# A change to a kernel

A Trainium2 kernel in raw Bass. Each change is traced through the code before it is run; then its result is given, and at the end why.

## The inputs

From the reference program:

~~~python
D_MODEL = 1024
BATCH = 1
SEQ = 256
DEPTH = 2
N_A_LAYERS = DEPTH // 2
N_B_LAYERS = DEPTH - N_A_LAYERS
A_CHUNK = 128
A_GROUPS = 8
A_WIDTH = 2 * D_MODEL
A_GROUP_DIM = A_WIDTH // A_GROUPS
B_HEADS = 16
B_HEAD_DIM = D_MODEL // B_HEADS
B_BLOCK = 256
B_TOPK = 3
B_QCHUNK = 32
N_EXPERTS = 64
TOP_K = 8
N_GROUPS = 8
TOPK_GROUPS = 4
EXPERT_DIM = 256
SHARED_DIM = 256
ROUTED_SCALE = 2.5
MOE_ROW_BLOCK = 128
RMS_EPS = 1e-6
LN_EPS = 1e-5
NEG_INF = -1e30
POOL_GROUPS = 4
POOL_GROUP_DIM = 128
POOL_WIDTH = POOL_GROUPS * POOL_GROUP_DIM
POOL_WINDOWS = (2, 4, 8, 16)
LRU_HEADS = 10
LRU_HEAD_DIM = 128
LRU_WIDTH = LRU_HEADS * LRU_HEAD_DIM
CONV_WIDTH = 4
LRU_C = 8.0
D_FF = 2816
EPS = 1e-6
IN_WIDTH = POOL_WIDTH + 2 * LRU_WIDTH + 2 * D_MODEL
_drawn_inputs = setup_inputs
def setup_inputs(seed=0):
    out = dict(first_inputs(seed))
    for name, value in second_inputs(seed + 1).items():
        if name != "x":
            out[name + "_2"] = value
    return out
def setup_inputs(seed=0):
    import zlib
    import numpy as np
    out = dict(_drawn_inputs(seed))
    spreads = {}
    factors = {'norm_mix': 8.0,
     'norm_ffn': 2.809,
     'a_b_in': 8.0,
     'a_ln_g': 8.0,
     'a_ln_b': 8.0,
     'a_b_s': 8.0,
     'kv_norm': 8.0,
     'kv_ada_b': 8.0,
     'norm_ffn1_2': 4.689,
     'norm_mix_2': 3.841,
     'pool_b_2': 54.765,
     'conv_b_2': 3.251,
     'lru_b_a_2': 48.228,
     'lru_b_x_2': 24.067,
     'norm_ffn2_2': 5.632,
     'final_norm_2': 8.777}
    for name, (base, spread) in spreads.items():
        noise = np.random.default_rng([zlib.crc32(name.encode()), seed]).standard_normal(out[name].shape)
        drawn = base * np.exp(spread * noise) if base else spread * noise
        out[name] = __import__('jax').numpy.asarray(drawn.astype(out[name].dtype))
    for name, factor in factors.items():
        out[name] = (out[name] * factor).astype(out[name].dtype)
    return out
~~~

## The kernel

This version passes the check below. Parts that the changes do not touch are left out, as marked.

~~~python
import math
from contextlib import ExitStack
import concourse.bass as bass
from concourse import mybir
F32 = mybir.dt.float32
F32R = mybir.dt.float32r
U32 = mybir.dt.uint32
ALU = mybir.AluOpType
ACT = mybir.ActivationFunctionType
AX = mybir.AxisListType
P = 128
D = 1024
K = D // P
S = 256
TT = S // P
W = 256
# ... lines 17 to 22 left out
HEADS = 16
DH = 64
PAIRS = HEADS // 2
KEYS = 3 * P
SLOTS = 64
OVER = 32
# ... lines 29 to 48 left out
VECTORS = [0, 1, 2, 3, 4, 6, 7, 12, 13, 8, 9, 10, 5, 11]
FILLS = {"ada_first": (0, 2), "ada_gm": (2, 3), "ada_ffn": (3, 5)}
GAINED = ["gm", "at"]
HALF = 512
# ... lines 53 to 57 left out
UPDATES = ["gm", "moe0", "at", "moe1", "fin", "ffn1_0", "mix_0", "ffn2_0", "ffn1_1", "mix_1", "ffn2_1"]
NORMS = ["in"] + UPDATES
TURNED = [n for n in range(len(NORMS)) if NORMS[n] not in ("moe1", "ffn2_1")]
def moe_pairs():
    base = [("base", e) for e in range(E)]
    over = [("over", j) for j in range(OVER)]
# ... lines 64 to 90 left out
        self.at = {}
    def book(self, what, key, count=1):
        self.at[what, key] = self.n.get(what, 0)
        self.n[what] = self.at[what, key] + count
    def own(self, bk, key, count=1):
        self.book(bk, key, count)
        self.book("own" + bk, key, count)
    def pair(self, key, count, own=True):
# ... lines 99 to 102 left out
        for bk in "GUBM":
            self.own(bk, "norm_" + NORMS[n])
    def row(self, key):
        for bk in "MB":
# ... lines 107 to 127 left out
        key = f"moe{m}"
# ... lines 129 to 155 left out
        for part in ("gp", "gl", "yp", "yl"):
            b.book("Y", f"{part}_{l}")
        for bk in "GUBM":
# ... lines 159 to 175 left out
def build(nc, A, out):
    b = book_all()
    with ExitStack() as ctx:
# ... lines 179 to 183 left out
        def over(name, home, at, shape, dt=F32):
            return nc.alloc_sbuf_tensor_at(name, shape, dt, offset=place[home] + 4 * at)
        def sem(name):
            return ctx.enter_context(nc.semaphore(name))
# ... lines 188 to 190 left out
        h_hi = sb("h_hi", [P, K, S], F32R)
        h_lo = sb("h_lo", [P, K, S], F32R)
# ... lines 193 to 196 left out
        arena = sb("arena", [P, 16448])
# ... lines 198 to 208 left out
        before = sb("before", [P, P])
# ... lines 210 to 223 left out
        coef = sb("coef", [P, 5, K])
# ... lines 225 to 238 left out
        bank = {
            "Y": ctx.enter_context(nc.psum_tensor("Y", [P, TT, D], F32)),
            "G": ctx.enter_context(nc.psum_tensor("G", [P, 2, S], F32)),
            "U": ctx.enter_context(nc.psum_tensor("U", [P, 2, S], F32)),
            "B": ctx.enter_context(nc.psum_tensor("B", [P, 2, S], F32)),
            "M": ctx.enter_context(nc.psum_tensor("M", [P, 2, S], F32)),
        }
        Y = bank["Y"]
        def area(at, *dims):
            n = 1
            for d in dims:
                n *= d
            v = arena[:, at:at + n]
            names = "abcd"[:len(dims)]
            if len(dims) == 1:
                return v
            return v.rearrange(f"p ({' '.join(names)}) -> p {' '.join(names)}", **dict(zip(names, dims)))
# ... lines 256 to 283 left out
        moe_bias, moe_row = area(1024, D), area(2048, D)
        xr_hi = over("xr_hi", "h", 0, [P, TT, K, P], F32R)
        xr_lo = over("xr_lo", "arena", 14336, [P, TT, K, P], F32R)
        gathered = [over("gathered0", "h_hi", 0, [P, K, S]), over("gathered1", "h_lo", 0, [P, K, S])]
        assert place["part_hi"] == place["ring"] + 4 * RING * UNIT
        assert place["part_lo"] == place["part_hi"] + 4 * SPLIT * UNIT
        wide = over("wide", "ring", 0, [P, RING + 2 * SPLIT, UNIT])
        select = rows_hi[:].rearrange("p b c s -> p b (c s)").rearrange("p b (t n) -> p b t n", t=TT)
        turned_select = rows_lo[:].rearrange("p b c s -> p (b c) s")
        y_hi = over("y_hi", "arena", 4096, [P, D], F32R)
        y_lo = over("y_lo", "arena", 4096 + D, [P, D], F32R)
        spare = area(6144, 4, UNIT)
        qt_ = area(0, K, S)
        kt_ = area(2048, K, S)
# ... lines 298 to 303 stand in the diff
        spans = (slice(0, P), slice(P, KEYS))
        raw_scores = Y[:].rearrange("p t (h n) -> p (t h) n", n=HALF)
        u_lru = area(0, LH, PADC + S)
        vconv = area(2592, LH, S)
        gl = area(5152, LH, S)
        ra = area(7712, LH, S)
        ia = area(10272, LH, S)
        tl = arena[:, 0:LH * S].rearrange("p (a b) -> p a b", a=LH)
        pl0 = area(12832, 4, PADP + S)
        pl1 = area(7712, 4, PADP + S)
        pl2 = area(10272, 4, PADP + S)
        gpool = h[:].rearrange("p k s -> p (k s)").rearrange("p (t d) -> p t d", t=TT)
        glru = area(13888, TT, D)
        wa = area(13888, LH, P)
        wx = area(15168, LH, P)
        poolw = sb("poolw", [P, 4, P])
        late_row = poolw[:].rearrange("p a n -> p (a n)")
        mixed = area(12832, 4, S)
# ... lines 322 to 327 stand in the diff
        rms = stat[:, 58:60]
        def ring_pairs(m):
            r0 = (b.at["unit", f"moe{m}"] + 3 + FIRST) % RING
# ... lines 331 to 337 left out
        def quarter(v, j):
            return v[:, j // 2, (j % 2) * HALF:(j % 2 + 1) * HALF]
# ... lines 340 to 353 left out
        coef_ready = sem("coef_ready")
# ... lines 355 to 358 left out
        filled = {n: sem("filled" + n) for n in "GUBM"}
        drained = {n: sem("drained" + n) for n in "YGUBM"}
# ... lines 361 to 367 left out
        out_done = sem("out_done")
        consts = sem("consts")
        pool_step = sem("pool_step")
# ... lines 371 to 376 stand in the diff
        taken_ready = sem("taken_ready")
        pick_ready = sem("pick_ready")
        row_list = sem("row_list")
# ... lines 380 to 394 left out
        scores_ready = sem("scores_ready")
        scores_read = sem("scores_read")
# ... lines 397 to 412 left out
        def pair_bank(f):
            return "GU"[f % 2]
        order = arrivals()
        def arrival(n, turn=0):
            at = order.index(("unit", n)) if n < GM_UNITS else n + FIRST
            return at % RING, turn * (16 * PER_TURN // RING) + 16 * (at // RING + 1)
        def wait_done(eng, n, turn=0):
            eng.wait_ge(unit_done, turn * PER_TURN + (n + 1))
        def wait_full(eng, bk, key, i=0):
            eng.wait_ge(filled[bk], i + (b.at["own" + bk, key] + 1))
        def wait_pair_full(eng, key, f):
            wait_full(eng, pair_bank(f), key, f // 2)
        def wait_drained(eng, bk, key, i=0):
            eng.wait_ge(drained[bk], i + (b.at[bk, key] + 1))
        def wait_pair_drained(eng, key, f):
            wait_drained(eng, pair_bank(f), key, f // 2)
        def wait_free(eng, bk, key, i=0):
            n = i + b.at[bk, key]
            if not (isinstance(n, int) and n == 0):
                eng.wait_ge(drained[bk], n)
        def wait_pair_free(eng, key, f):
            wait_free(eng, pair_bank(f), key, f // 2)
        xv = A["x"][0].rearrange("(t p) d -> p t d", p=P)
        gm = [(ws, A["a_w_s"][0].rearrange("g t s -> t g s")),
# ... lines 437 to 448 left out
        for at, name in ((2, "norm_ffn"), (5, "norm_ffn1_2"), (7, "norm_mix_2"), (9, "norm_ffn2_2")):
# ... lines 450 to 475 left out
        def _(eng):
# ... lines 477 to 500 left out
            def load(src, wide, n=None, turn=0):
# ... lines 502 to 513 left out
                dst = ring[:, slot, :]
# ... lines 515 to 518 left out
            def swiglu(groups, gate, up, down, gate0=None, up0=None, down0=None):
                part = {"gate": (gate, K), "up": (up, K), "down": (down, 2)}
# ... lines 521 to 621 left out
        def _(eng):
# ... lines 623 to 630 left out
            for t in range(TT):
                part = mask[:, spans[t]]
# ... lines 633 to 676 left out
        def _(eng):
            rounded = [0]
            def next_hi(count=1, turn=0):
                for _ in range(count):
                    n = rounded[0]
                    rounded[0] += 1
                    if n >= b.n["unit"]:
                        continue
                    slot, landing = arrival(n, turn)
                    eng.wait_ge(landed[slot], landing)
                    if n >= SPLIT:
                        eng.wait_ge(unit_done, turn * PER_TURN + (n - SPLIT + 1))
                    eng.activation(part_hi[:, n % SPLIT, :], ring[:, slot, :], ACT.Copy).then_inc(hi_ready, 1)
# ... lines 690 to 701 left out
            def norm_out(n, outs, coefs=0):
                if coefs:
                    eng.wait_ge(coef_ready, coefs)
                for q, bk in enumerate("GUBM"):
                    wait_full(eng, bk, "norm_" + NORMS[n])
                    for dst, gain, shift in outs:
                        for c in range(2):
                            k = 2 * q + c
                            o = eng.activation(dst[:, k, :], bank[bk][:, c, :], ACT.Identity, scale=gain[:, k:k + 1],
                                               bias=shift[:, k:k + 1] if shift is not None else 0.0)
                    o.then_inc(drained[bk], 1)
            def vec(v):
                return ada[:, v * K:(v + 1) * K]
            def experts(m):
                key = f"moe{m}"
                coef_m, shift = coef[:, 1 + 2 * m], vec(3 + 6 * m)
                def gather_out(nb, f, bk="M"):
                    wait_full(eng, bk, f"{key}g{nb}_{f}")
                    for c in range(2):
                        k = 2 * f + c
                        o = eng.activation(gathered[nb % 2][:, k, :], bank[bk][:, c, :], ACT.Identity,
                                           scale=coef_m[:, k:k + 1], bias=shift[:, k:k + 1])
                    o.then_inc(drained[bk], 1)
                def y_round_out(p):
                    for half, bk in enumerate("UB"):
                        wait_full(eng, "U", f"{key}down{p}") if half == 0 else wait_full(eng, "B", key + "pairs", p)
                        if half == 0 and p:
                            eng.wait_ge(scattered, NP * m + p)
                        eng.activation(y_hi[:, half * HALF:(half + 1) * HALF], bank[bk][:].rearrange("p a s -> p (a s)"),
                                       ACT.Copy).then_inc(y_round, 1)
# ... lines 732 to 751 left out
            def silu_group(key, n, turn=0):
                wait_done(eng, b.at["unit", key] + max(3 * n - 1, 0), turn)
                eng.wait_ge(drained["U"], turn * GROUPS_PER_TURN + (b.at["U", key] + n))
                eng.activation(silu, bank["G"][:], ACT.Silu).then_inc(drained["G"], 1)
# ... lines 756 to 770 left out
            for dst, src in early:
                eng.dma_start(dst, src, allow_slow_non_contiguous=True).then_inc(early_in, 16)
            for dst, src in gm:
                eng.dma_start(dst, src).then_inc(gm_in, 16)
# ... lines 775 to 780 left out
            eng.activation(sp[:, 1], sp[:, 0], ACT.Exp, scale=-1.0).then_inc(soft_b, 1)
            eng.dma_start(lng, A["a_ln_g"][0].partition_broadcast(P)).then_inc(ln_in, 16)
            eng.dma_start(lnb, A["a_ln_b"][0].partition_broadcast(P)).then_inc(ln_in, 16)
            for f in range(16):
                bk = pair_bank(f)
                wait_done(eng, b.at["unit", "gm"] + f)
                if f == 9:
                    eng.wait_ge(var_ready, 1)
                    eng.activation(stat[:, 50:55:4], stat[:, 49:54:4], ACT.Sqrt, bias=eps[:, 1:2]).then_inc(std_ready, 1)
                if f < 8:
                    eng.activation(vtok[:, :, f * W:(f + 1) * W], bank[bk][:], ACT.Gelu_apprx_tanh)\
                       .then_inc(drained[bk], 1)
                else:
# ... lines 794 to 796 left out
                    eng.activation(ut[:, 2 * g, :], bank[bk][:, 0, :], ACT.Gelu_apprx_tanh, bias=bias_u[:, g, 0:1])
                    eng.activation(ut[:, 2 * g + 1, :], bank[bk][:, 1, :], ACT.Gelu_apprx_tanh,
                                   bias=bias_u[:, g, 1:2]).then_inc(drained[bk], 1)
                next_hi()
            next_hi(CHUNK_GROUPS - 1)
            for m in range(2):
                norm_squares(1 + 2 * m)
                norm_out(1 + 2 * m, [(h, coef[:, 1 + 2 * m], vec(3 + 6 * m))], 2 + 3 * m)
                next_hi()
                wait_full(eng, "M", f"moe{m}scores")
                eng.activation(score, bank["M"][:, 0, 0:TT * E].rearrange("p (t e) -> p t e", t=TT), ACT.Sigmoid)\
                   .then_inc(drained["M"], 1)
                eng.wait_ge(h_ready, 4 * (1 if m == 0 else 4) + 4)
                for t in range(TT):
                    eng.activation(xr_hi[:, t], x[:, t, :].rearrange("p (n k) -> p k n", k=K), ACT.Identity,
                                   scale=rms[:, t:t + 1]).then_inc(xr_round, 1)
                wait_done(eng, b.at["unit", f"moe{m}"])
                eng.activation(silu, bank["G"][:], ACT.Silu).then_inc(drained["G"], 1)
                experts(m)
# ... lines 816 to 830 stand in the diff
                        for head in range(2):
                            for t in range(TT):
                                i = 2 * t + head
# ... lines 834 to 839 stand in the diff
                            eng.activation(pt[:, pair % 2, head, :], bank[bk][:].rearrange("p a s -> p (a s)")[:, 0:KEYS],
                                           ACT.Copy).then_inc(drained[bk], 1)
                    def heads_out(pair):
                        bk = "BM"[pair % 2]
# ... lines 844 to 850 stand in the diff
                            heads_out(pair - 2)
                    turned(PAIRS - 1)
                    heads_out(PAIRS - 2)
                    heads_out(PAIRS - 1)
                    next_hi(3)
            norm_squares(4)
            for l in range(LAYERS):
                norm_squares(5 + 3 * l)
                norm_out(5 + 3 * l, [(h, gains[:, 5 + l], None)])
                next_hi()
# ... lines 861 to 865 left out
                norm_out(6 + 3 * l, [(h, gains[:, 7 + l], None)])
                next_hi()
                for f in range(12):
                    bk = pair_bank(f)
                    wait_done(eng, b.at["unit", f"mix_{l}"] + f)
                    if f < 2:
                        eng.activation(pl0[:, 2 * f:2 * f + 2, PADP:], bank[bk][:], ACT.Copy).then_inc(drained[bk], 1)
                    elif f < 7:
                        g = 2 * (f - 2)
                        eng.activation(u_lru[:, g:g + 2, PADC:], bank[bk][:], ACT.Copy).then_inc(drained[bk], 1)
                    else:
                        g = 2 * (f - 7)
                        eng.activation(gl[:, g:g + 2, :], bank[bk][:], ACT.Gelu_apprx_tanh).then_inc(drained[bk], 1)
                    next_hi()
                for hd in range(LH):
# ... lines 881 to 884 left out
                    eng.activation(ia[:, hd, :], bank[bk][:, 1, :], ACT.Sigmoid, bias=bx[:, l, hd:hd + 1])\
                       .then_inc(drained[bk], 1)
# ... lines 887 to 898 left out
                for part, dst in enumerate((gpool, glru)):
                    wait_done(eng, b.at["unit", f"mix_{l}"] + 12 + 4 * part + 3)
                    for j in range(4):
                        last = eng.activation(quarter(dst, j), quarter(Y, j), ACT.Sigmoid)
                    last.then_inc(drained["Y"], 1)
                    if part == 0:
                        eng.wait_ge(square_ready, l + 1)
                        eng.activation(tl, tl, ACT.Sqrt).then_inc(root_ready, 1)
                    next_hi(4)
                next_hi(2 + 5 + 4 - 4 - 1)
# ... lines 909 to 911 left out
                norm_out(7 + 3 * l, [(h, gains[:, 9 + l], None)])
                next_hi()
# ... lines 914 to 916 left out
        def _(eng):
            mm = eng.matmul
            def wait_unit(n, turn=0):
                eng.wait_ge(lo_ready, turn * PER_TURN + (n + 1))
                return part_hi[:, n % SPLIT, :], part_lo[:, n % SPLIT, :]
            def exact(out, w, x, start, stop, **more):
# ... lines 923 to 939 stand in the diff
                    if bias is not None:
                        mm(bank[bk][:, t, :], lhsT=ones[0:1, :], rhs=bias, start=True, stop=False)
# ... lines 942 to 948 stand in the diff
                u = [view_b(p) for p in parts]
                for t in range(TT):
                    ts = slice(t * P, (t + 1) * P)
                    for half in range(2):
                        hs = slice(half * HALF, (half + 1) * HALF)
                        for c in range(2):
                            hi, lo = rows(c)
                            last = exact(Y[:, t, hs], (hi[:, ts], lo[:, ts]), [v[:, c, hs] for v in u], first and c == 0,
                                         end and c == 1)
                last.then_inc(unit_done, 1)
            def split_rows(n, turn=0):
                eng.wait_ge(rows_ready, turn * GROUPS_PER_TURN + (n + 1))
                return lambda c: (rows_hi[:, n % 2, c, :], rows_lo[:, n % 2, c, :])
            def h_rows(q):
                return lambda c: (h_hi[:, 2 * q + c, :], h_lo[:, 2 * q + c, :])
            def norm_turn(n):
                i = TURNED.index(n)
                for t in range(TT):
                    eng.wait_ge(diag_ready, TT * i + t + 1)
                    for k in range(K):
                        bk = "GUBM"[k // 2]
                        if t == 0 and k % 2 == 0:
                            wait_free(eng, bk, "norm_" + NORMS[n])
                        o = mm(bank[bk][:, k % 2, t * P:(t + 1) * P], lhsT=x[:, t, k::K], rhs=diag[:, t, :], start=True,
                               stop=True)
                        if t == 1 and k % 2:
                            o.then_inc(filled[bk], 1)
            def swiglu(key, groups, ready):
                unit0 = b.at["unit", key]
                def up_part(n, turn=0, rdy=None):
                    for q, bk in enumerate("GU"):
                        parts = wait_unit(unit0 + max(3 * n - 1, 0) + q, turn)
                        wait_free(eng, bk, key, turn * GROUPS_PER_TURN + n)
                        up_matmuls(parts, bk, True, rdy if q == 0 else None)
                def down_part(n, turn=0, end=False):
                    parts = wait_unit(unit0 + 3 * n + 4 - end * 2, turn)
# ... lines 985 to 997 left out
            def experts(m, ready):
# ... lines 999 to 1021 left out
                def shared_down(rows, parts, n):
                    t, half = n // 2, n % 2
                    ts, hs = slice(t * P, (t + 1) * P), slice(half * HALF, (half + 1) * HALF)
                    u = [view_b(v) for v in parts]
                    for c in range(2):
                        hi, lo = rows(c)
# ... lines 1028 to 1030 left out
                def ranks():
# ... lines 1032 to 1040 left out
                    last.then_inc(filled["M"], 1)
                def blocks_before():
                    wait_drained(eng, "M", key + "rank")
                    wait_free(eng, "M", key + "prefix")
                    mm(Mf[0:E, 0, 0:1], lhsT=before[0:E, 0:E], rhs=count[:, 2:3], start=True, stop=True)\
                        .then_inc(filled["M"], 1)
                def turn_tables():
# ... lines 1048 to 1052 left out
                    last.then_inc(filled["M"], 1)
                def over_tables():
                    eng.wait_ge(pick_ready, m + 1)
                    wait_drained(eng, "M", key + "turnw")
                    wait_free(eng, "M", key + "over")
                    for t in range(TT):
                        ts = slice(t * P, (t + 1) * P)
# ... lines 1060 to 1066 left out
                def gather(nb, f, bk="M"):
# ... lines 1068 to 1076 left out
                    last.then_inc(filled[bk], 1)
                def slot_tables(p):
                    eng.wait_ge(gated_ready, NP * m + p + 1)
                    wait_free(eng, "M", f"{key}S{p}")
                    for t in range(TT):
                        last = eng.transpose(Mf[:, 0, t * P:(t + 1) * P], gated_select[p % 2][:, t, :], ident[:])
                    last.then_inc(filled["M"], 1)
# ... lines 1084 to 1096 left out
                def turn_hidden(p):
# ... lines 1098 to 1101 left out
                    last.then_inc(filled["M"], 1)
                def down(p):
                    wait_drained(eng, "M", f"{key}T{p}")
                    u = [landed_down(p, tile) for tile in range(2)]
                    for half, bk in enumerate("UB"):
                        wait_free(eng, "U", f"{key}down{p}") if half == 0 else wait_free(eng, "B", pairs, p)
# ... lines 1108 to 1114 left out
                        last.then_inc(filled[bk], 1)
# ... lines 1116 to 1123 left out
                def gain_row_half(half):
                    eng.wait_ge(late_step, 2 * (LATE_FIRST[m] + LATES[m] - FIRST))
                    wait_free(eng, "M", f"{key}row{half}")
                    part = share(VECTORS.index(5 + 6 * m))[:, half * HALF:(half + 1) * HALF]
                    mm(Mf[:].rearrange("p a s -> p (a s)"), lhsT=ones[:], rhs=part, start=True, stop=True).then_inc(filled["M"], 1)
                def late_columns(i):
# ... lines 1130 to 1135 left out
                    last.then_inc(filled["M"], 1)
                units = []
                for q, bk in enumerate("GU"):
                    parts = wait_unit(unit0 + q)
# ... lines 1140 to 1142 left out
                parts = wait_unit(unit0 + 2)
# ... lines 1144 to 1176 left out
                    if p + 1 < NP:
                        slot_tables(p + 1)
                for t in range(TT):
                    for half in range(2):
# ... lines 1181 to 1192 stand in the diff
                for i in range(a, z):
                    eng.wait_ge(ada_ready, i + 1)
                    for j in range(K):
# ... lines 1196 to 1198 left out
                last.then_inc(filled["M"], 1)
            def turn_ws():
                eng.wait_ge(consts, 2)
                for f, bk in enumerate("BM"):
# ... lines 1203 to 1205 left out
                    last.then_inc(filled[bk], 1)
# ... lines 1207 to 1209 left out
            def sv(g):
                bk = pair_bank(g)
                wait_pair_free(eng, "sv", g)
                for c in range(2):
                    for t in range(TT):
                        o = bank[bk][:, c, t * P:(t + 1) * P]
                        mm(o, lhsT=vtok[:, t, g * W + c:(g + 1) * W:2], rhs=wst[:, g, :], start=True, stop=False)
                        last = mm(o, lhsT=ones[0:1, :], rhs=bs_row[0:1, g * P:(g + 1) * P], start=False, stop=True)
                last.then_inc(filled[bk], 1)
            for n in range(GM_UNITS):
                if n < 16:
                    parts = wait_unit(n)
                    wait_pair_free(eng, "gm_in", n)
                    if n < 8:
                        rows_matmuls(parts, pair_bank(n), bv_row[0:1, n * W:(n + 1) * W], 0 if n == 0 else None)
                    else:
                        up_matmuls(parts, pair_bank(n), True)
                else:
# ... lines 1228 to 1230 left out
                        sv(0)
                    if g + 1 < CHUNK_GROUPS:
                        sv(g + 1)
# ... lines 1234 to 1243 stand in the diff
                norm_turn(1 + 2 * m)
                ready = 4 * (1 if m == 0 else 4)
                wait_free(eng, "M", key + "scores")
                for bk in "GUB":
                    wait_drained(eng, bk, "norm_" + NORMS[1 + 2 * m])
# ... lines 1249 to 1254 left out
                last.then_inc(filled["M"], 1)
                experts(m, ready)
                if m == 1:
# ... lines 1258 to 1272 stand in the diff
                    for t in range(TT):
                        for head in range(2):
                            rows = slice(DH * head, DH * head + DH)
# ... lines 1276 to 1281 stand in the diff
                        wait_free(eng, bk, "heads", pair)
                        o = bank[bk][:].rearrange("p a s -> p (a s)")
                        for n in range(3):
                            last = eng.transpose(o[:, n * P:(n + 1) * P], prob[:, pair % 2, head, n * P:(n + 1) * P], ident[:])
                        last.then_inc(filled[bk], 1)
                def values(pair):
# ... lines 1288 to 1291 left out
                    for t in range(TT):
                        for head in range(2):
                            rows = slice(DH * head, DH * head + DH)
                            at = (2 * pair + head) * DH
                            last = mm(bank[bk][rows, 0, t * P:S], lhsT=va[:, t, at:at + DH],
# ... lines 1297 to 1308 stand in the diff
                for q in range(4):
                    if q == 3:
                        row_fill("at")
                    down_matmuls(wait_unit(at0 + 12 + q), split_rows(b.at["down", "at"] + q), q == 0, q == 3)
            for l in range(LAYERS):
# ... lines 1314 to 1317 left out
                for f in range(12):
                    parts = wait_unit(unit + f)
                    wait_pair_free(eng, f"in_{l}", f)
                    up_matmuls(parts, pair_bank(f), False, 4 * (6 + 3 * l) if f == 0 else None)
                eng.wait_ge(lru_in, 48 * (l + 1))
                for f in range(2):
# ... lines 1324 to 1328 left out
                    last.then_inc(filled["M"], 1)
                for hd in range(LH):
# ... lines 1331 to 1334 left out
                    mm(bank[bk][:, 1, :], lhsT=wx[:, hd, :], rhs=vconv[:, hd, :], start=True, stop=True)\
                        .then_inc(filled[bk], 1)
                for part in range(2):
                    if part:
                        wait_drained(eng, "Y", f"gp_{l}")
                    for q in range(4):
                        down_matmuls(wait_unit(unit + 12 + 4 * part + q), h_rows(q), q == 0, q == 3)
# ... lines 1342 to 1348 left out
                for t in range(TT):
                    eng.wait_ge(sum_ready, TT * l + t + 1)
                    for k in range(K):
# ... lines 1352 to 1355 left out
                        if t == 1 and k % 2:
                            o.then_inc(filled[bk], 1)
# ... lines 1358 to 1363 left out
        def _(eng):
# ... lines 1365 to 1369 left out
            def mark(ins):
                steps[0] += 1
                ins.then_inc(dve_step, 1)
                return steps[0]
            def add_share(n):
# ... lines 1375 to 1377 left out
                dst, q = share(n // 4), n % 4
# ... lines 1379 to 1391 left out
            def next_lo(count=1, turn=0, shared=True):
                for _ in range(count):
                    n = split_off[0]
                    split_off[0] += 1
                    if n >= b.n["unit"]:
                        continue
                    slot, _ = arrival(n)
                    eng.wait_ge(hi_ready, turn * PER_TURN + (n + 1))
                    eng.tensor_tensor(part_lo[:, n % SPLIT, :], ring[:, slot, :], part_hi[:, n % SPLIT, :].bitcast(F32),
                                      ALU.subtract).then_inc(lo_ready, 1)
                    if shared and n < 2 * ADA_MORE and n % 2 == 0:
                        add_share(ADA_FIRST + n // 2)
            def split(src, n, read=None, turn=0):
                if read is not None:
                    wait_done(eng, read, turn)
                hi = rows_hi[:, n % 2]
# ... lines 1408 to 1426 stand in the diff
                    eng.wait_ge(rms_ready, TT * n + t + 1)
                    link(eng.reciprocal(rms[:, t:t + 1], rms[:, t:t + 1]))
                    if n in TURNED:
                        eng.tensor_scalar(diag[:, t, :], ident[:], rms[:, t:t + 1], None, ALU.mult).then_inc(diag_ready, 1)
            def spread_gain(gain, to=gain_diag):
                col = gain.unsqueeze(1).broadcast_to([P, P, K])
                eng.tensor_tensor(to.rearrange("p (q k) -> p q k", k=K),
                                  ident[:].unsqueeze(2).broadcast_to([P, P, K]), col, ALU.mult).then_inc(gain_ready, 1)
            def update(last_unit, gain, row=None):
                if row is not None:
                    for half, bk in enumerate("MB"):
                        wait_full(eng, bk, "row_" + row)
                        eng.tensor_copy(gain_row[:, half * HALF:(half + 1) * HALF], bank[bk][:].rearrange("p a s -> p (a s)"))\
                           .then_inc(drained[bk], 1)
# ... lines 1441 to 1454 left out
            def hidden_group(key, n, turn=0):
# ... lines 1456 to 1458 left out
                wait_done(eng, b.at["unit", key] + max(3 * n, 1), turn)
                eng.wait_ge(rows_ready, i4 + (b.at["down", key] + n))
                eng.tensor_tensor(hidden, silu, bank["U"][:], ALU.mult).then_inc(drained["U"], 1)
# ... lines 1462 to 1473 left out
            def add_late(n):
                dst, q = share(n // 4), n % 4
                for c in range(2):
                    eng.wait_ge(late_in[c], 16 * (n - FIRST + 1))
                    scale = cact[:, 2 * q + c:2 * q + c + 1]
# ... lines 1479 to 1485 left out
            def experts(m):
# ... lines 1487 to 1504 left out
                def tables_out(p):
                    wait_full(eng, "M", f"{key}S{p}")
                    eng.tensor_reduce(slot_gate[:, p % 2:p % 2 + 1], Mf[:, 0, :], AX.X, ALU.max)
                    eng.tensor_scalar(turned_select[:, (2 - 2 * odd + p) % 4, :], Mf[:, 0, :], 0.0, None, ALU.is_gt)\
                       .then_inc(drained["M"], 1)
                def picks():
                    wait_full(eng, "M", key + "prefix")
                    eng.tensor_copy(count[:, 3:4], Mf[0:E, 0, 0:1]).then_inc(drained["M"], 1)
# ... lines 1513 to 1520 left out
                def turned_tables_out():
                    wait_full(eng, "M", key + "turnw")
                    eng.tensor_copy(turned_rank[:], Mf[0:E, 0, :])
                    eng.tensor_copy(wt[:], Mf[0:E, 1, :]).then_inc(drained["M"], 1)
                def over_tables_out():
                    wait_full(eng, "M", key + "over")
# ... lines 1527 to 1529 left out
                    eng.tensor_copy(over_gate, Mf[:, 0, TT * OVER:2 * TT * OVER].rearrange("p (t n) -> p t n", t=TT))\
                       .then_inc(drained["M"], 1)
                    wait_drained(eng, "M", key + "over")
                def gated_hidden(p):
                    eng.wait_ge(silu_ready, NP * m + p + 1)
                    wait_drained(eng, "M", f"{key}S{p}")
                    eng.scalar_tensor_tensor(out=swi[:, 2 + p % 2, :], in0=bank["G"][:, 1, :], scalar=slot_gate[:, p % 2:p % 2 + 1],
                                             in1=swi[:, p % 2, :], op0=ALU.mult, op1=ALU.mult).then_inc(drained["G"], 1)
# ... lines 1538 to 1623 left out
            def vec(v):
                return ada[:, v * K:(v + 1) * K]
            def coefficient(at, gain, scale):
                eng.scalar_tensor_tensor(out=coef[:, at, :], in0=vec(scale), scalar=1.0, in1=gains[:, gain, :],
                                         op0=ALU.add, op1=ALU.mult).then_inc(coef_ready, 1)
            def modulation(fill):
                wait_full(eng, "M", fill)
                vs = sorted(VECTORS[slice(*FILLS[fill])])
                runs = [v for v in vs if v - 1 not in vs]
                for v in runs:
                    z = v
                    while z in vs:
                        z += 1
                    o = eng.tensor_tensor(ada[:, v * K:z * K], bank["M"][:, 0, v * K:z * K], adab[:, v * K:z * K], ALU.add)
                o.then_inc(drained["M"], 1)
                wait_drained(eng, "M", fill)
# ... lines 1640 to 1669 left out
            for f, bk in enumerate("BM"):
                wait_full(eng, bk, "ws")
                eng.tensor_copy(wst[:, 4 * f:4 * f + 4, :], bank[bk][:].rearrange("p a (g s) -> p (a g) s", g=2))\
                   .then_inc(drained[bk], 1)
# ... lines 1674 to 1685 left out
            for t in range(TT):
                mv = stat[:, 48 + 4 * t:52 + 4 * t]
                link(eng.reciprocal(mv[:, 3:4], mv[:, 2:3]))
                link(eng.tensor_scalar(vtok[:, t, :], vtok[:, t, :], mv[:, 0:1], mv[:, 3:4], ALU.subtract, ALU.mult))
# ... lines 1690 to 1692 left out
            next_lo(7)
            for g in range(CHUNK_GROUPS):
                bk = pair_bank(g)
                wait_pair_drained(eng, "gm_in", 8 + g)
                wait_pair_full(eng, "sv", g)
                uu = ut[:, 2 * g:2 * g + 2, :]
                eng.tensor_tensor(uu, uu, bank[bk][:], ALU.mult).then_inc(drained[bk], 1)
                wait_pair_drained(eng, "sv", g)
# ... lines 1701 to 1709 stand in the diff
            for m in range(2):
                key = f"moe{m}"
                norm_scale(1 + 2 * m)
                split_h(h, "norm_" + NORMS[1 + 2 * m])
                next_lo()
                link(eng.memset(grp12[:, :, 8:12], TOP))
                wait_drained(eng, "M", key + "scores")
                link(eng.tensor_tensor(choice, score, rbias[:, m:m + 1, :].broadcast_to([P, TT, E]), ALU.add))
                for t in range(TT):
                    for g in range(EG):
                        s = mark(eng.max(best8[:, t, g, :], choice[:, t, g * 8:(g + 1) * 8]))
# ... lines 1721 to 1736 left out
                next_lo()
                if m == 1:
                    break
                coefficient(2, 1, 7)
# ... lines 1741 to 1752 stand in the diff
                    eng.scalar_tensor_tensor(out=smx[:, q], in0=raw_scores[:, 2 * q:2 * q + 2, 0:KEYS], scalar=DH ** -0.5,
                                             in1=mask[:].unsqueeze(1).broadcast_to([P, 2, KEYS]), op0=ALU.mult, op1=ALU.add)\
                       .then_inc(scores_read, 1)
                    eng.wait_ge(scores_read, pair + 1)
                    for t in range(TT):
                        s = mark(eng.tensor_reduce(nmax[:, q, 2 * t:2 * t + 2], smx[:, q, :, spans[t]], AX.X, ALU.max))
                    eng.wait_ge(dve_step, s)
                    eng.tensor_scalar(nmax[:, q, 4:8], nmax[:, q, 0:4], -1.0, None, ALU.mult).then_inc(nmax_ready, 1)
                def normalise(pair):
                    q = pair % 2
                    eng.wait_ge(exp_done, pair + 1)
                    link(eng.reciprocal(nmax[:, q, 12:16], nmax[:, q, 8:12]))
                    for t in range(TT):
                        part = prob[:, q, :, spans[t]]
# ... lines 1767 to 1775 stand in the diff
                for q in range(4):
                    wait_drained(eng, "B", "heads", q)
                    wait_drained(eng, "M", "heads", q)
# ... lines 1779 to 1785 stand in the diff
            for t in range(TT):
                eng.scalar_tensor_tensor(out=x[:, t, :], in0=x[:, t, :], scalar=rms[:, t:t + 1], in1=final_row,
                                         op0=ALU.mult, op1=ALU.mult).then_inc(x_ready, 1)
            next_lo()
            for l in range(LAYERS):
                norm_scale(5 + 3 * l)
                split_h(h, "norm_" + NORMS[5 + 3 * l])
                next_lo()
# ... lines 1794 to 1797 left out
                split_h(h, "norm_" + NORMS[6 + 3 * l])
                next_lo()
# ... lines 1800 to 1802 left out
                next_lo(2)
                for f in range(2):
                    wait_pair_drained(eng, f"in_{l}", f)
                src = pl0
                for n in range(4):
                    dst = pl1 if n % 2 == 0 else pl2
                    w = 1 << n
                    link(eng.tensor_tensor(dst[:, n:4, PADP:], src[:, n:4, PADP:], src[:, n:4, PADP - w:PADP + S - w], ALU.add))
                    src = dst
# ... lines 1812 to 1835 left out
                for f in range(2):
# ... lines 1837 to 1841 left out
                    o.then_inc(drained["M"], 1)
# ... lines 1843 to 1864 left out
                def gated(dst, last_unit):
# ... lines 1866 to 1868 left out
                    o.then_inc(drained["Y"], 1)
# ... lines 1870 to 1922 left out
~~~

## The check

Each version is built for the chip and then run in the instruction-level simulator with its race detector on. The run must end, and the outputs must be finite and agree with the reference within bounds. A version can fail by a data race, a semaphore race, a deadlock, NaN or inf, wrong values, a read of memory that it has not written, or a refusal by the build. The simulator fills memory that was never written with NaN and refuses most reads of bytes that still belong to an earlier tile. The race detector takes semaphore waits and drains, with what follows from them, as order. Queue order serves between TensorE's matmuls and transposes, except in the row-tile case below; on another engine it does not order a compute instruction's write after an earlier compute instruction's read, whatever the distance. It also counts as data races, when nothing orders them, two engines on one PSUM bank and 32-partition quadrant, reads included; two matmuls from different row tiles of one tiling mode into one bank and quadrant; and two Pool instructions in which different Q7 cores both read or both write the same 16 partitions, the cores being counted from each operand's start partition. A wait on an engine's compute instruction covers its earlier compute instructions. Most reads of SBUF or PSUM bytes last written under another tensor's name are refused, padding included.

## Change 1, to the kernel above

~~~diff
--- before.py
+++ after.py
@@ -298,6 +298,8 @@
         va = area(4096, TT, D)
         ot = area(6144, K, S)
         hkv = area(8192, K, S)
+        q_hi = over("q_hi", "arena", 10240, [P, K, S], F32R)
+        q_lo = over("q_lo", "arena", 12288, [P, K, S], F32R)
         smx = area(10240, 2, 2, KEYS)
         prob = area(11776, 2, 2, KEYS)
         pt = area(13312, 2, 2, KEYS)
@@ -322,6 +324,7 @@
         otok = area(0, TT, D)
         gain_diag = area(0, D)
         gain_row = area(0, D)
+        gm_diag = area(8192, D)
         scaled_y = h[:].rearrange("p k s -> p (k s)").rearrange("p (t d) -> p t d", t=TT)
         final_row = area(3072, D)
         squares = stat[:, 56:58]
@@ -371,6 +374,7 @@
         cact_ready = sem("cact_ready")
         x_ready = sem("x_ready")
         sq_done = sem("sq_done")
+        query_out = sem("query_out")
         rms_ready = sem("rms_ready")
         out_ready = sem("out_ready")
         route_consts = sem("route_consts")
@@ -816,15 +820,21 @@
                 next_hi(2)
                 if m == 0:
                     norm_squares(2)
-                    norm_out(2, [(h, coef[:, 2], vec(6)), (hkv, coef[:, 4], vec(12))], 4)
+                    eng.wait_ge(coef_ready, 4)
+                    for q, bk in enumerate("GUBM"):
+                        wait_full(eng, bk, "norm_" + NORMS[2])
+                        for c in range(2):
+                            k = 2 * q + c
+                            o = eng.activation(h[:, k, :], bank[bk][:, c, :], ACT.Identity, scale=coef[:, 2, k:k + 1],
+                                               bias=vec(6)[:, k:k + 1])
+                        o.then_inc(query_out, 1)
+                    for q, bk in enumerate("GUBM"):
+                        for c in range(2):
+                            k = 2 * q + c
+                            o = eng.activation(hkv[:, k, :], bank[bk][:, c, :], ACT.Identity, scale=coef[:, 4, k:k + 1],
+                                               bias=vec(12)[:, k:k + 1])
+                        o.then_inc(drained[bk], 1)
                     next_hi()
-                    for f in range(12):
-                        bk = pair_bank(f)
-                        wait_done(eng, b.at["unit", "at"] + f)
-                        dst = (qt_, kt_)[f // 4][:, 2 * (f % 4):2 * (f % 4) + 2, :] if f < 8 \
-                            else va[:, :, (f - 8) * W:(f - 7) * W]
-                        eng.activation(dst, bank[bk][:], ACT.Copy).then_inc(drained[bk], 1)
-                        next_hi()
                     def exponents(pair):
                         eng.wait_ge(nmax_ready, pair + 1)
                         q = pair % 2
@@ -834,6 +844,15 @@
                                 o = eng.activation(prob[:, q, head, spans[t]], smx[:, q, head, spans[t]], ACT.Exp,
                                                    bias=nmax[:, q, 4 + i:5 + i], accum_out=nmax[:, q, 8 + i:9 + i])
                         o.then_inc(exp_done, 1)
+                    for f in range(12):
+                        bk = pair_bank(f)
+                        wait_done(eng, b.at["unit", "at"] + f)
+                        dst = (qt_, kt_)[f // 4][:, 2 * (f % 4):2 * (f % 4) + 2, :] if f < 8 \
+                            else va[:, :, (f - 8) * W:(f - 7) * W]
+                        eng.activation(dst, bank[bk][:], ACT.Copy).then_inc(drained[bk], 1)
+                        next_hi()
+                        if f in (8, 9):
+                            exponents(f - 8)
                     def turned(pair):
                         for head, bk in enumerate("GU"):
                             wait_full(eng, bk, "heads", pair)
@@ -844,7 +863,8 @@
                         wait_full(eng, bk, "heads", pair // 2)
                         eng.activation(ot[:, pair, :], bank[bk][:, 0, :], ACT.Copy).then_inc(drained[bk], 1)
                     for pair in range(PAIRS):
-                        exponents(pair)
+                        if pair >= 2:
+                            exponents(pair)
                         if pair >= 1:
                             turned(pair - 1)
                         if pair >= 2:
@@ -923,17 +943,19 @@
                 mm(out, lhsT=w[0], rhs=x[0], start=start, stop=False, **more)
                 mm(out, lhsT=w[0], rhs=x[1], start=False, stop=False, **more)
                 return mm(out, lhsT=w[1], rhs=x[0], start=False, stop=stop, **more)
-            def up_matmuls(parts, bk, stride2, ready=None):
+            def up_matmuls(parts, bk, stride2, ready=None, h_parts=(h_hi, h_lo)):
+                hi, lo = h_parts
                 u = [view_a(p) for p in parts]
                 for c in range(2):
                     cs = slice(c, None, 2) if stride2 else slice(c * P, (c + 1) * P)
                     for k in range(K):
                         if ready is not None and c == 0:
                             eng.wait_ge(h_ready, ready + k // 2 + 1)
-                        last = exact(bank[bk][:, c, :], [v[:, k, cs] for v in u], (h_hi[:, k, :], h_lo[:, k, :]),
+                        last = exact(bank[bk][:, c, :], [v[:, k, cs] for v in u], (hi[:, k, :], lo[:, k, :]),
                                      k == 0, k == K - 1)
                 last.then_inc(unit_done, 1)
-            def rows_matmuls(parts, bk, bias=None, ready=None):
+            def rows_matmuls(parts, bk, bias=None, ready=None, h_parts=(h_hi, h_lo)):
+                hi, lo = h_parts
                 u = [view_a(p) for p in parts]
                 for t in range(TT):
                     ts = slice(t * P, (t + 1) * P)
@@ -942,7 +964,7 @@
                     for k in range(K):
                         if ready is not None and t == 0:
                             eng.wait_ge(h_ready, ready + k // 2 + 1)
-                        last = exact(bank[bk][:, t, :], (h_hi[:, k, ts], h_lo[:, k, ts]), [v[:, k, :] for v in u],
+                        last = exact(bank[bk][:, t, :], (hi[:, k, ts], lo[:, k, ts]), [v[:, k, :] for v in u],
                                      bias is None and k == 0, k == K - 1)
                 last.then_inc(unit_done, 1)
             def down_matmuls(parts, rows, first, end):
@@ -1181,12 +1203,12 @@
                         scatter(NP - 1, t, half)
             eng.wait_ge(consts, 1)
             eng.wait_ge(x_in, 16)
-            def row_fill(key):
+            def row_fill(key, of=gain_diag):
                 eng.wait_ge(gain_ready, GAINED.index(key) + 1)
                 for half, bk in enumerate("MB"):
                     wait_free(eng, bk, "row_" + key)
                     mm(bank[bk][:].rearrange("p a s -> p (a s)"), lhsT=ones[:],
-                       rhs=gain_diag[:, half * HALF:(half + 1) * HALF], start=True, stop=True).then_inc(filled[bk], 1)
+                       rhs=of[:, half * HALF:(half + 1) * HALF], start=True, stop=True).then_inc(filled[bk], 1)
             def ada_fill(fill):
                 a, z = FILLS[fill]
                 wait_free(eng, "M", fill)
@@ -1234,10 +1256,10 @@
                     down_matmuls(wait_unit(n), split_rows(g), g == 0, g == 7)
                 if n == 8:
                     turn_ws()
-                if n == 21:
+                if n == 18:
                     ada_fill("ada_gm")
-                if n == 22:
-                    row_fill("gm")
+                if n == 20:
+                    row_fill("gm", gm_diag)
             ada_fill("ada_ffn")
             for m in range(2):
                 key = f"moe{m}"
@@ -1258,15 +1280,6 @@
                     break
                 norm_turn(2)
                 at0 = b.at["unit", "at"]
-                for f in range(12):
-                    parts = wait_unit(at0 + f)
-                    wait_pair_free(eng, "qkv", f)
-                    if f < 8:
-                        up_matmuls(parts, pair_bank(f), False, {0: 4 * 2, 4: 4 * 3}.get(f))
-                    else:
-                        rows_matmuls(parts, pair_bank(f))
-                for f in range(12):
-                    wait_pair_drained(eng, "qkv", f)
                 def scores(pair):
                     if pair >= 2:
                         eng.wait_ge(scores_read, pair - 1)
@@ -1276,6 +1289,21 @@
                             last = mm(raw_scores[:, 2 * (pair % 2) + head, spans[t]], lhsT=qt_[rows, pair, t * P:(t + 1) * P],
                                       rhs=kt_[rows, pair, 0:(t + 1) * P], start=True, stop=True)
                     last.then_inc(scores_ready, 1)
+                for f in range(12):
+                    parts = wait_unit(at0 + f)
+                    wait_pair_free(eng, "qkv", f)
+                    of = (q_hi, q_lo) if f < 4 else (h_hi, h_lo)
+                    if f < 8:
+                        up_matmuls(parts, pair_bank(f), False, {0: 4 * 2, 4: 4 * 3}.get(f), of)
+                    else:
+                        rows_matmuls(parts, pair_bank(f), h_parts=of)
+                    if f == 7:
+                        for part in (0, 4):
+                            wait_pair_drained(eng, "qkv", part)
+                        scores(0)
+                        scores(1)
+                for f in range(12):
+                    wait_pair_drained(eng, "qkv", f)
                 def turn(pair):
                     eng.wait_ge(prob_ready, pair + 1)
                     for head, bk in enumerate("GU"):
@@ -1297,12 +1325,10 @@
                                       rhs=pt[:, pair % 2, head, 2 * t * P:(2 + t) * P], start=(t == 0), stop=(t == 1),
                                       skip_group_check=True)
                     last.then_inc(filled[bk], 1)
-                scores(0)
-                scores(1)
                 for pair in range(PAIRS):
-                    turn(pair)
                     if pair + 2 < PAIRS:
                         scores(pair + 2)
+                    turn(pair)
                     if pair >= 1:
                         values(pair - 1)
                 values(PAIRS - 1)
@@ -1408,19 +1434,22 @@
                 eng.tensor_copy(hi, src).then_inc(rows_round, 1)
                 eng.wait_ge(rows_round, turn * GROUPS_PER_TURN + (n + 1))
                 eng.tensor_tensor(rows_lo[:, n % 2], src, hi.bitcast(F32), ALU.subtract).then_inc(rows_ready, 1)
-            def split_h(src, key):
+            def split_h(src, key, hi=h_hi, lo=h_lo):
                 halves = []
                 for q, bk in enumerate("GUBM"):
                     part = slice(2 * q, 2 * q + 2)
-                    wait_drained(eng, bk, key)
-                    halves.append(mark(eng.tensor_copy(h_hi[:, part, :], src[:, part, :])))
+                    if key is None:
+                        eng.wait_ge(query_out, q + 1)
+                    else:
+                        wait_drained(eng, bk, key)
+                    halves.append(mark(eng.tensor_copy(hi[:, part, :], src[:, part, :])))
                     if q:
-                        lo_h(src, q - 1, halves)
-                lo_h(src, 3, halves)
-            def lo_h(src, q, halves):
+                        lo_h(src, q - 1, halves, hi, lo)
+                lo_h(src, 3, halves, hi, lo)
+            def lo_h(src, q, halves, hi, lo):
                 part = slice(2 * q, 2 * q + 2)
                 eng.wait_ge(dve_step, halves[q])
-                eng.tensor_tensor(h_lo[:, part, :], src[:, part, :], h_hi[:, part, :].bitcast(F32), ALU.subtract)\
+                eng.tensor_tensor(lo[:, part, :], src[:, part, :], hi[:, part, :].bitcast(F32), ALU.subtract)\
                    .then_inc(h_ready, 1)
             def norm_scale(n):
                 for t in range(TT):
@@ -1701,9 +1730,10 @@
                 split(uu, g, 16 + g - 2 if g >= 2 else None)
                 if g:
                     next_lo()
+                if g == 4:
+                    modulation("ada_gm")
+                    spread_gain(vec(2), gm_diag)
             next_lo()
-            modulation("ada_gm")
-            spread_gain(vec(2))
             update(GM_UNITS - 1, None, "gm")
             modulation("ada_ffn")
             coefficient(1, 2, 4)
@@ -1741,12 +1771,6 @@
                 coefficient(4, 4, 13)
                 norm_scale(2)
                 next_lo()
-                split_h(h, "norm_moe0")
-                next_lo(5)
-                wait_done(eng, b.at["unit", "at"] + 3)
-                split_h(hkv, "norm_moe0")
-                coefficient(3, 3, 10)
-                next_lo(8)
                 def maxima(pair):
                     q = pair % 2
                     eng.wait_ge(scores_ready, pair + 1)
@@ -1767,9 +1791,23 @@
                         o = eng.tensor_tensor(part, part, nmax[:, q, 12 + 2 * t:14 + 2 * t].unsqueeze(2)
                                               .broadcast_to([P, 2, (t + 1) * P]), ALU.mult)
                     o.then_inc(prob_ready, 1)
+                split_h(h, None, q_hi, q_lo)
+                next_lo(2)
+                split_h(hkv, "norm_moe0")
+                coefficient(3, 3, 10)
+                next_lo(5)
                 maxima(0)
+                next_lo()
                 maxima(1)
-                for pair in range(PAIRS):
+                next_lo()
+                normalise(0)
+                next_lo(2)
+                normalise(1)
+                next_lo()
+                maxima(2)
+                next_lo()
+                maxima(3)
+                for pair in range(2, PAIRS):
                     normalise(pair)
                     if pair + 2 < PAIRS:
                         maxima(pair + 2)
@@ -1779,7 +1817,8 @@
                     split(ot[:, 2 * q:2 * q + 2, :], b.at["down", "at"] + q, b.at["unit", "at"] + 12 + q - 2 if q >= 2 else None)
                     if q:
                         next_lo()
-                spread_gain(vec(8))
+                    if q == 1:
+                        spread_gain(vec(8))
                 update(b.at["unit", "at"] + 15, None, "at")
             norm_scale(4)
             eng.wait_ge(final_in, 16)
~~~

### Trace

1. Hunks in order.
 - Views: q_hi/q_lo (F32R) over arena words 10240–12288 and 12288–14336; gm_diag at arena 8192–9216; semaphore query_out.
 - ScalarE: norm_out(2) unrolled into an h pass (query_out, 4 increments) and an hkv pass (drained G,U,B,M); exponents(0) and (1) moved behind f=8 and f=9.
 - TensorE: up_matmuls/rows_matmuls take h_parts; row_fill takes a source; ada_gm moves from n=21 to 18, row "gm" from 22 to 20; scores(0),(1) move behind f=7; scores(pair+2) now precedes turn(pair).
 - VectorE: split_h/lo_h take targets; modulation("ada_gm") and spread_gain move to g=4; next_lo/maxima/normalise are interleaved differently; spread_gain(vec(8)) moves to q=1.

2. Does ScalarE's double pass over the norm banks collide with anything? The h pass reads G,U,B,M and increments query_out; the hkv pass rereads them and then does `o.then_inc(drained[bk], 1)`. TensorE's next write is f=0 into G behind `wait_pair_free(eng, "qkv", f)`, which needs that drain. VectorE's split_h between the passes touches SBUF only. Each bank still gets one drain, so the booked counts hold. One engine makes all four query_out increments, in order, so `eng.wait_ge(query_out, q + 1)` covers h columns 2q and 2q+1.

3. q_hi/q_lo bytes: who held them, who takes them next? Before VectorE's first copy, query_out 1 implies ScalarE's wait on the norm fill, which follows every MoE matmul on TensorE. That fill also followed diag_ready, which covers VectorE's earlier MoE and update work. The MoE arena map is left out, but its engine users are behind this chain.

   The next writer is maxima(0), into smx words 10240–11008, after `eng.wait_ge(scores_ready, pair + 1)`. scores(0) is issued after f=7 on TensorE, and the Trainium skill's TensorE page states that matmuls complete in program order. The f=0..3 reads are therefore finished. exponents writes prob (11776–13312) after nmax_ready, which follows scores_ready; pt (13312–14848) comes later still.

   Name rule: smx, prob and pt are written through arena over all 384 keys before being read; q_hi and q_lo are written entirely by split_h before f=0 reads them. F32R matches the other operand of exact().

4. Can split_h(hkv) overwrite h_hi too early, now that the wait on unit 3 is gone? Units f<4 read q_hi/q_lo, so h_hi's last TensorE readers are in moe0, ordered by `wait_drained(eng, bk, key)`. h_ready: gm gives 1–4, moe0 5–8, queries 9–12, keys 13–16. f=0 waits 8+k//2+1 and f=4 waits 12+k//2+1. Both match, and moe1's ready=16 is still right.

5. Are scores(0),(1) ready after f=7? They read qt_ and kt_ pairs 0 and 1, written by evictions f=0 and f=4. The waits are `for part in (0, 4)`: both are G, at indices 0 and 2, giving G counts base+1 and base+3. They write Y: pair 0 half-banks 0–1, pair 1 half-banks 2–3, one head per bank, so the two row tiles never share a bank. Y's previous readers in the MoE update precede diag_ready, on which norm_turn(2) waited.

6. Deadlock: unit counts. VectorE's next_lo from the moe0 start to the moe1 start was 1+1+1+5+8+3 = 19, which is 3 MoE plus 16 attention units. It is now 1+1+1+2+5+1+1+2+1+1+3 = 19. ScalarE's next_hi is 1+2+1+12+3 = 19, unchanged.

   Offset: experts use unit0+2 before the update, and the next_lo just before `if m == 1` follows that update, so the one at MoE start must be unit 2. The one before the break is then attention unit 0, and the one after norm_scale(2) is unit 1. ScalarE likewise emits unit f+3 after eviction f, with 0–2 before the loop.

7. Running VectorE against that:
 - `next_lo(2)` is units 2,3; hi 3 needs f=0, which has its query split.
 - keys split; `next_lo(5)` is 4–8; hi 8 needs f=5, whose key rows are ready.
 - maxima(0) needs f=7 and scores(0); lo 7 is out.
 - next_lo 9 (hi after f=6); maxima(1); next_lo 10 (hi after f=7).
 - normalise(0) needs exponents(0), after f=8 and hi 11; lo 8 is out and nmax_ready 1 was given.
 - 11,12: hi 12 follows f=9, behind exponents(0) only.
 - normalise(1) needs exponents(1) after f=9; nmax_ready 2 given.
 - 13: hi after f=10, lo 10 out. maxima(2) needs scores(2), after f=11 and all drains; lo 11 is out.
 - 14: hi after f=11. maxima(3) needs scores(3), behind turn(0), which has prob_ready 1.
 The q loop gives 15, then moe1's 0 and 1. No cycle.

8. Middle and last pairs. TensorE: scores(2), turn(0), scores(3), turn(1), values(0), scores(4), turn(2). scores(4) waits scores_read 3, from maxima(2), already issued. VectorE's normalise(2) waits exp_done 3; ScalarE reaches exponents(2) after turned(0), from turn(0). maxima(4) then finds scores(4), which waits on neither normalise(2) nor turn(2). For pairs 6 and 7 there are no more scores and normalise alternates with turn as before.

9. Double-buffer reuse. maxima(2) rewrites smx slot 0 after normalise(0) saw exp_done 1; maxima(3) rewrites slot 1 after exp_done 2. Does exponents(2) rewrite prob slot 0 while turn(0) reads it? turned(0) precedes it on ScalarE and waits both heads fills. Does its accum_out into nmax 8:12 race normalise(0)'s read? It waits nmax_ready 3, a later VectorE instruction. normalise(2)'s rewrite of 12:16 follows exp_done 3, which carries nmax_ready 3 back over normalise(0).

10. gm rows. ada_fill at n=18 waits ada_ready 3. ADA_FIRST is left out, but vectors 0 and 1 are needed before gm, so eight shares come earlier, and vector 2 ends by about unit 6. M's order stays ws, ada_gm, row_gm, ada_ffn. VectorE at g=4 waits that fill after unit 18, and TensorE needs nothing more from VectorE to give it. row_fill at n=20 needs gain_ready 1 and M drained by modulation; both come at g=4.

    gain_row at word 0 is now written with row "gm" filled before sv(6) and sv(7). Could those still be reading there? VectorE has passed `wait_pair_full(eng, "sv", g)` for g=7 before update, so they are complete.

11. gm_diag at 8192–9216 is written while sv(5) may run. The gm arena map (lines 256–283) is left out, so whether wst or ut lies there cannot be read. The move away from word 0 suits vtok being live, and no printed view live at that point covers 8192.

12. spread_gain(vec(8)) at q=1 writes words 0–1024, once qt_. scores(7) was seen by maxima(7), so its readers are finished; row_fill("at") still waits gain_ready 2 at q=3. vec(8) dates from earlier modulation.

13. Weighing: no printed line leaves an access unordered or a count short. The riskiest new access is smx over q_hi, closed by maxima's scores_ready wait behind f=7. The residue is the unseen owner of 8192–9216 during gm, which would show as a race or wrong values. The forecast is a pass.

Verdict before the run: it passes the check (chance of passing: 85 in 100).

### Result

The version passed the check. It also gave the right result on a Trainium2 chip.

## Why change 1 passed

A near version failed with a data race:

~~~text
RaceCondition: Single-core race (core 0)
WRITE(arena) without proper synchronization with prior op READ(hkv_hi_57) which is PE instruction #4197, but this WRITE is only synchronized with PE instructions through #4191.
Prior Instruction I-10741 :  PE Matmult out=[dt.float32@G_set:[[512, 128], [1, 256]]] in=[dt.float32r@part_lo_set+4096:[[6144, 128], [1, 256]], dt.float32r@hkv_hi_57_set:[[2048, 128], [1, 128]]] start_tensor_calc=False stop_tensor_calc=False tile_size=(128, 128) tile_position=(0, 0) 
[cut]
~~~

From that version to this one:

~~~diff
--- before.py
+++ after.py
@@ -299,6 +299,6 @@
         ot = area(6144, K, S)
         hkv = area(8192, K, S)
-        hkv_hi = over("hkv_hi", "arena", 10240, [P, K, S], F32R)
-        hkv_lo = over("hkv_lo", "arena", 12288, [P, K, S], F32R)
+        q_hi = over("q_hi", "arena", 10240, [P, K, S], F32R)
+        q_lo = over("q_lo", "arena", 12288, [P, K, S], F32R)
         smx = area(10240, 2, 2, KEYS)
         prob = area(11776, 2, 2, KEYS)
@@ -1293,5 +1293,5 @@
                     parts = wait_unit(at0 + f)
                     wait_pair_free(eng, "qkv", f)
-                    of = (h_hi, h_lo) if f < 4 else (hkv_hi, hkv_lo)
+                    of = (q_hi, q_lo) if f < 4 else (h_hi, h_lo)
                     if f < 8:
                         up_matmuls(parts, pair_bank(f), False, {0: 4 * 2, 4: 4 * 3}.get(f), of)
@@ -1792,7 +1792,7 @@
                                               .broadcast_to([P, 2, (t + 1) * P]), ALU.mult)
                     o.then_inc(prob_ready, 1)
-                split_h(h, None)
+                split_h(h, None, q_hi, q_lo)
                 next_lo(2)
-                split_h(hkv, "norm_moe0", hkv_hi, hkv_lo)
+                split_h(hkv, "norm_moe0")
                 coefficient(3, 3, 10)
                 next_lo(5)
~~~

The place most easily broken is the shared range of arena words 10240–14336: `q_hi` and `q_lo` lie over what `smx`, `prob` and `pt` take later. `maxima(0)` now runs while the projections are unfinished. It writes `smx` once `scores_ready` reaches 1, and `scores(0)` is issued right after f=7, so that wait covers TensorE only through the last matmul of `scores(0)`.

`of = (q_hi, q_lo) if f < 4 else (h_hi, h_lo)` keeps this right. On TensorE only units 0 to 3 read the arena copies, all before `scores(0)`. Units 4 to 11 read `h_hi` and `h_lo`, which have their own bytes outside the arena.

The near version gave the arena copies to f=4..11. Its message names a read of `hkv_hi` as stationary operand with `part_lo` moving, output in G: the second matmul of `exact` in `rows_matmuls`. Likely it is f=8: if #4191 ends `scores(0)`, four matmuls of `scores(1)` follow, and #4197 is the second after them. The write is likely `smx` in `maxima(0)`; the message names only `arena`.

The rule comes from the check as stated: a semaphore wait on an engine's compute instruction covers its earlier compute instructions, so later reads stay unordered.

The trace in hindsight. The forecast was right. Step 3 decided it: f=0..3 are the only TensorE readers of `q_hi`/`q_lo` and precede `scores_ready`.

Loose: step 12, "vec(8) dates from earlier modulation". `FILLS` covers `VECTORS[0:5]`, vectors 0 to 4; vector 8 likely comes by the `add_late`/`late_columns` path, largely left out. Step 5, "half-banks": 512 fp32 fill a whole 2 KiB bank; its one head per bank stands. Step 3's "The MoE arena map is left out" is too broad: `y_hi`, `y_lo`, `xr_lo` and `spare` are printed, and `spare`, four units from word 6144, covers the `q_hi` and `q_lo` range if a unit is K × W = 2048 words; its users are left out.

The recounts hold: 19 units before and after on both engines, `h_ready` 9–12 and 13–16.

Step 10's "by about unit 6" is a guess, since ADA_FIRST is left out; step 11 rested on the left-out gm arena map. The pass settles that neither raced nor hung in the check; the separate chip run gave the right result.

To carry over. When a consumer is moved ahead of the end of a loop and writes over a buffer that the loop reads, list which trips read that buffer and check that the last of them precedes the instruction whose semaphore the consumer waits on.
